# A change to a kernel

A Trainium2 kernel in raw Bass. Each change is traced through the code before it is run; then its result is given, and at the end why.

## The inputs

From the reference program:

~~~python
D_MODEL = 1024
BATCH = 1
SEQ = 256
DEPTH = 2
HEAD_DIM = 64
N_HEADS = D_MODEL // HEAD_DIM
N_HEADS_A = N_HEADS // 4
N_HEADS_B = N_HEADS // 4
N_HEADS_C = N_HEADS - N_HEADS_A - N_HEADS_B
WIDTH_A = N_HEADS_A * HEAD_DIM
WIDTH_B = N_HEADS_B * HEAD_DIM
WIDTH_C = N_HEADS_C * HEAD_DIM
DIFF_DIM = HEAD_DIM // 2
ROPE_THETA = 500000.0
ROPE_FRACTION = 4
Q_BLOCK = 128
MOBA_BLOCK = 256
MOBA_TOPK = 3
MOBA_Q_CHUNK = 32
DILATED_PATTERNS = ((128, 1), (512, 4), (2048, 16))
SW_BLOCK = 128
D_FF = ((8 * D_MODEL // 3 + 255) // 256) * 256
CONV_WIDTH = 3
EPS = 1e-6
NEG_INF = -1e30
DEPTH_2 = 1
SSM_WIDTH = D_MODEL // 2
SSM_GROUP = 16
SSM_GROUPS = SSM_WIDTH // SSM_GROUP
SSM_STATE = 64
DT_MIN = 1e-3
DT_MAX = 1e-1
ATTN_HEADS = 8
ATTN_KV_HEADS = 2
ATTN_WIDTH = ATTN_HEADS * HEAD_DIM
IDX_HEADS = 8
IDX_DIM = 32
TOPK_MAX = 256
ROPE_THETA_2 = 10000.0
NEG_BIG = -1e30
PEER_HEADS = 8
PEER_KEYS = 128
PEER_EXPERTS = PEER_KEYS * PEER_KEYS
PEER_KEY_DIM = 128
PEER_TOPK = 16
def setup_inputs(seed=0):
    out = dict(first_inputs(seed))
    for name, value in second_inputs(seed + 1).items():
        if name != "x":
            out[name + "_2"] = value
    return out
def setup_inputs(seed=0):
    import zlib
    import numpy as np
    out = dict(_drawn_inputs(seed))
    spreads = {}
    factors = {'a_re_2': 200.0,
     'norm_f_g_2': 22.961,
     'a_im_2': 32.4,
     'log_dt_2': 34.992,
     'b_re_2': 35.432,
     'b_im_2': 35.992,
     'c_re_2': 38.952,
     'c_im_2': 38.976}
    for name, (base, spread) in spreads.items():
        noise = np.random.default_rng([zlib.crc32(name.encode()), seed]).standard_normal(out[name].shape)
        drawn = base * np.exp(spread * noise) if base else spread * noise
        out[name] = __import__('jax').numpy.asarray(drawn.astype(out[name].dtype))
    for name, factor in factors.items():
        out[name] = (out[name] * factor).astype(out[name].dtype)
    return out
~~~

## The kernel

This version passes the check below. Parts that the changes do not touch are left out, as marked.

~~~python
import math
from contextlib import ExitStack
import numpy as np
import concourse.bass as bass
from concourse import mybir
F32 = mybir.dt.float32
F32R = mybir.dt.float32r
I32 = mybir.dt.int32
U32 = mybir.dt.uint32
BF16 = mybir.dt.bfloat16
ALU = mybir.AluOpType
ACTF = mybir.ActivationFunctionType
# ... lines 13 to 25 left out
K_ID, K_IOTA, K_MC, K_MD, K_CA, K_SA, K_CI, K_SI, K_INV, K_T = 0, 128, 256, 768, 1280, 1344, 1408, 1440, 1472, 1484
# ... lines 27 to 38 left out
    def up(self, *events):
        self.n += self.step
        for ev in events:
            self.values[ev] = self.n
        return self.sem
class Engine:
    def __init__(self, e, counting):
        self.e, self.counting, self.met = e, counting, {}
    def wait_ge(self, signal, *events):
        if not events:
            value = signal.n
        elif self.counting:
            value = 0
        else:
            value = max(signal.values[ev] for ev in events)
        if value > self.met.get(signal.name, 0):
            self.met[signal.name] = value
            self.e.wait_ge(signal.sem, value)
class Count:
    def then_inc(self, sem, n):
        return self
# ... lines 60 to 68 left out
def program(nc, x_d, pos_d, consts_d, smalls_d, win_d, wout_d, wup_d, wdown_d, rows_d, wu_d, wqkv_d, wqk_d, wga_d, wsm_d,
            wglu_d, wsu_d, wau_d, wout2_d, wpq_d, keys_d, ut_d, vt_d, out_d, spill_d):
    with ExitStack() as ctx:
# ... lines 72 to 75 left out
        ids = scoped(ctx, "ids", 128)
# ... lines 77 to 79 left out
        hw, sel_s = scoped(ctx, "hw", 2304), scoped(ctx, "sel_s", 2304)
# ... lines 81 to 85 left out
        con_s = scoped(early, "con", 1664)
# ... lines 87 to 105 left out
        proj = scoped(sc_2, "proj", 2128)[:, :].rearrange("p (t n) -> p t n", t=2)
# ... lines 107 to 109 left out
        BT = scoped(sc_2, "BT", 1024)[:, :].rearrange("p (j i s) -> p j i s", j=2, i=4)
        cw = scoped(sc_2, "cw", 1024)[:, :]
        gy = scoped(sc_2, "gy", 1024)[:, :].rearrange("p (i t) -> p i t", i=4)
# ... lines 113 to 121 left out
        banks = [ctx.enter_context(nc.psum_tensor(f"bank{i}", [128, 512], F32)) for i in range(8)]
        def signal(name, step=1):
            return Signal(ctx.enter_context(nc.semaphore(name)), name, step)
        pe_out, act_out, dve_out, pool_out = [signal(n) for n in ("pe_out", "act_out", "dve_out", "pool_out")]
# ... lines 126 to 131 left out
        plan, first = [], {}
# ... lines 133 to 138 left out
        for L in range(DEPTH):
            stage(("row", "n", L), [(rows_d[L], 1024, False)])
            stage(("win", L), sum([quarters(win_d[L, n]) for n in range(6)], []))
# ... lines 142 to 144 left out
            stage(("wdown", L), [(wdown_d[L, f], 1024, True) for f in range(NTILE)])
# ... lines 146 to 166 left out
        held, halves_of, before, halved = [], [], {}, {}
# ... lines 168 to 181 left out
        normed = [first["wup", L] for L in range(DEPTH)] + [first["win", 1], first["wpq"]]
        lower = []
        for i in range(n_units):
            if i < 6:
                lower.append("pd"[i % 2])
            elif first["ut"] <= i < first["ut"] + J_GATE:
# ... lines 188 to 194 stand in the diff
            elif i >= first["ut"]:
                lower.append("dp"[i % 2])
            elif i >= first["wpq"]:
                lower.append("dp"[i % 2])
            elif i in (first["wout2"] + 5, first["wout2"] + 7):
                lower.append("d")
            elif i >= first["wglu"]:
                lower.append("p")
            else:
                L = 0 if i < first["row", "n", 1] else 1
                if first["row", "n", L] + 7 <= i < first["wdown", L] - 5 and not (L == 0 and i < first["win", 0] + 6):
                    lower.append("ddp"[i % 3])
                elif first["wdown", L] <= i < first["wdown", L] + 6:
                    lower.append("p")
                elif first["wdown", L] + 6 <= i < first["wdown", L] + NTILE:
# ... lines 210 to 238 left out
        def con(c, n):
            return con_s[:, c - 128:c - 128 + n]
# ... lines 241 to 247 left out
        iota = con(K_IOTA, 128)
        maskC = con(K_MC, 512).rearrange("p (t k) -> p t k", t=2)
        maskD = con(K_MD, 512).rearrange("p (t k) -> p t k", t=2)
# ... lines 251 to 261 left out
        dt_, xr, th, rr, fr = [stat(16) for _ in range(5)]
        sn, cn, sh, e1, kr, ki = [stat(16) for _ in range(6)]
        t16 = [stat(16) for _ in range(4)]
        lam = [stat(1) for _ in range(DEPTH)]
# ... lines 266 to 268 left out
        rlam = [stat(4) for _ in range(2)]
# ... lines 270 to 316 left out
        def pair_of(maps, c):
            return [i for i in (c, c + 1) if 0 <= i < len(maps) and maps[i]]
# ... lines 319 to 322 left out
        att2 = tab_s[:, 0:3072]
        kk_s, ki_s = tab_s[:, 4096:4608], tab_s[:, 4608:4864]
        rel = [sel_s[:, 0:1024].rearrange("p (h s) -> p h s", h=8), tab_s[:, 0:2048].rearrange("p (h s) -> p h s", h=8)]
        sc = [sel_s[:, 1024 + 256 * t:1280 + 256 * t] for t in range(2)]
        mask2 = [sel_s[:, 1536 + 256 * t:1792 + 256 * t] for t in range(2)]
        ya = tab_s[:, 3072:4096].rearrange("p (t n) -> p t n", t=2)
        ropeQ_tmp = [gates[:, 0, 1024:1664], gates[:, 1, 1024:1664], tab_s[:, 0:640], tab_s[:, 4096:4736]]
# ... lines 330 to 339 stand in the diff
        Br = [ssb[:, 1024 + 512 * j:1536 + 512 * j].rearrange("p (n c) -> p n c", n=16) for j in range(2)]
        tmpb = ssb[:, 2048:2560].rearrange("p (n c) -> p n c", n=16)
        Cr, nCi = cw[:, 0:512], cw[:, 512:1024]
        nCr = gy[:, 2:4, :].rearrange("p i t -> p (i t)")
        prod, *turned_z = [a.rearrange("p (a b t) -> p a b t", a=2, b=2) for a in (ssb[:, 0:1024], ssb[:, 1024:2048], ssv[:, 512:1536])]
# ... lines 345 to 348 left out
        srcs2 = [proj[:, :, 128 * j:128 * j + 128] for j in range(4)]
        srcs2 += [kk_s.rearrange("p (t c) -> p t c", t=2)[:, :, 128 * j:128 * j + 128] for j in range(2)]
        srcs2 += [proj[:, :, 768 + 128 * j:896 + 128 * j] for j in range(2)]
        srcs2 += [ki_s.rearrange("p (t c) -> p t c", t=2)]
        maps2 = []
        for t in range(2):
            for h in range(8):
                o = 64 * (h % 2)
                maps2.append((t + 1, qT2[o:o + 64, h // 2, tcols(t)], qT2[o:o + 64, 4 + h // 4, 0:128 * t + 128],
                              [proj[:, k, 640 + 64 * (h // 4):704 + 64 * (h // 4)] for k in range(2)],
# ... lines 359 to 368 left out
        S = RT(4096).rearrange("p (t n c) -> p t n c", t=2, n=16)
# ... lines 370 to 378 left out
        sel = RT(256).rearrange("p (a n) -> p a n", a=2)
# ... lines 380 to 393 left out
        bank_of = {}
        def ps(*item):
            return banks[bank_of[item]][:, :]
# ... lines 397 to 409 left out
        def sp(q):
            q.e.dma_start(x[:, 1, :], x_d[:, 1, :]).then_inc(x1_in.up("x"), 16)
            for i in range(n_units):
# ... lines 413 to 415 left out
                elif j is not None:
# ... lines 417 to 423 left out
        def pe(p):
            emptied = [None] * 8
            turn = [0]
            def rot(of=range(8)):
                turn[0] += 1
                return list(of)[turn[0] % len(of)]
            def claim(b):
                if emptied[b]:
                    p.wait_ge(emptied[b][0], *emptied[b][1:])
# ... lines 433 to 449 left out
            def turned(st, src, ncol, ts, after, of=range(8)):
                for t in ts:
                    for k0, n in parts(st, 0, ncol // 4):
                        b = rot(of)
                        claim(b)
                        p.wait_ge(*after(t, k0 // 4))
                        for k in range(n):
                            m = p.e.transpose(banks[b][:, k * 128:k * 128 + 128], src[:, t, (k0 + k) * 128:(k0 + k + 1) * 128], ids[:, :])
                        m.then_inc(pe_out.up(("T", st, t, k0)), 1)
                        bank_of["T", st, t, k0] = b
                        emptied[b] = (dve_out, ("hT", st, t, k0))
            def turned_whole(st, src, ts):
                for t in ts:
                    for q in range(2):
                        b = rot()
                        claim(b)
                        p.wait_ge(dve_out, ("nrm", st, t))
                        for k in range(4):
                            m = p.e.transpose(banks[b][:, k * 128:k * 128 + 128], src[:, t, (4 * q + k) * 128:(4 * q + k + 1) * 128], ids[:, :])
                        m.then_inc(pe_out.up(("T", st, t, q)), 1)
                        bank_of["T", st, t, q] = b
                        emptied[b] = (dve_out if q else act_out, ("hT", st, t, q))
            def by_tokens(tag, units, n_slabs, cw, nu, kper, off, ready, empties, of=range(8), skew=(), between=None, at=(0, 1), whole=hTw):
                for n in range(n_slabs):
                    bs = [rot(of), rot(of)]
# ... lines 475 to 477 left out
                    for h, t in order:
# ... lines 479 to 483 left out
                        if h == 0:
                            claim(b)
# ... lines 486 to 494 left out
                        if h == nu - 1:
                            bank_of[tag, n, t] = b
                            emptied[b] = empties(n, t)
                            m.then_inc(pe_out.up(("mm", tag, n, t), ("used", i) if t else None), 1)
                        elif t:
# ... lines 500 to 502 left out
            def by_features(tag, u0, n_slabs, kt, c2, off, ready, empties):
                for n in range(n_slabs):
                    i = u0 + n
                    unit(i)
                    for c in range(c2):
                        b = rot()
                        claim(b)
# ... lines 510 to 516 left out
                        bank_of[tag, c2 * n + c] = b
                        emptied[b] = empties(c2 * n + c)
                        m.then_inc(pe_out.up(("mm", tag, c2 * n + c), ("used", i) if c == c2 - 1 else None), 1)
            def run(gen):
                for _ in gen:
                    pass
# ... lines 523 to 532 left out
            def scores(tag, maps, c, ready):
                pair = pair_of(maps, c)
                for i in pair:
                    claim(score_bank(i))
                    ready(i)
                for i in pair:
# ... lines 539 to 541 left out
                    emptied[b] = (dve_out, ("msk", tag, i))
            def weights_turned(tag, maps, buf, c):
                for i in pair_of(maps, c):
                    b = turn_bank(c)
                    if i == c:
                        claim(b)
                    p.wait_ge(act_out, ("ex", tag, i))
                    for k in range(maps[i][0]):
                        o = 1024 + 256 * (i % NB) + 128 * k
                        m = p.e.transpose(banks[b][:, 256 * (i % 2) + 128 * k:256 * (i % 2) + 128 * k + 128], buf[:, o:o + 128], ids[:, :])
                    if i > c:
                        m.then_inc(pe_out.up(("eT", tag, c)), 1)
                        emptied[b] = (act_out if c // 2 % 2 else dve_out, ("eTc", tag, c))
            def weighted(tag, maps, buf, c, ready=None):
                for i in pair_of(maps, c):
# ... lines 557 to 560 left out
                    if oc == 0:
                        claim(ob)
                    mm(banks[ob][:, oc:oc + 64], [(buf[:, 2048 + 256 * (i % NB) + 128 * k:2176 + 256 * (i % NB) + 128 * k], v[k]) for k in range(nk)]
                       ).then_inc(pe_out.up(("pv", tag, i)), 1)
            def kept_streaming(n, b):
                claim(b)
                for k in range(n):
                    p.e.transpose(banks[b][:, 128 * (k % 4):128 * (k % 4) + 128], ids[:, :], ids[:, :])
            p.wait_ge(id_in, "id")
            turned(("n", 0), mix, 8, (0, 1), lambda t, q: (dve_out, ("nrm", ("n", 0), t, q)))
            for L in range(DEPTH):
# ... lines 572 to 575 left out
                def v_ready(i):
                    n = (1, 2, 4, 5)[maps1[i][8]]
                    p.wait_ge(dve_out, ("ev", "win", L, n, 0))
                    p.wait_ge(act_out, ("ev", "win", L, n, 1))
                def qk_turned(js, of=(0, 1)):
                    for j in js:
                        b = rot(of)
                        claim(b)
                        p.wait_ge(pool_out if j // 4 else dve_out, ("rope", L, j // 4))
                        for s in range(2):
                            for t in range(2):
                                m = p.e.transpose(banks[b][:, s * 256 + t * 128:s * 256 + t * 128 + 128], qkv[:, t, qk_cols[j + s]:qk_cols[j + s] + 128], ids[:, :])
                        m.then_inc(pe_out.up(("qkT", L, j)), 1)
                        bank_of["qkT", L, j] = b
                        emptied[b] = (act_out if j // 2 % 2 else dve_out, ("qkT", L, j))
                def out_turned(g, of):
                    b = rot(of)
                    claim(b)
                    p.wait_ge(dve_out, ("mix", L, g))
                    for k in range(2):
                        for t in range(2):
                            m = p.e.transpose(banks[b][:, k * 256 + t * 128:k * 256 + t * 128 + 128], mix[:, t, 256 * g + 128 * k:256 * g + 128 * k + 128], ids[:, :])
                    m.then_inc(pe_out.up(("mT", L, g)), 1)
                    bank_of["mT", L, g] = b
                    emptied[b] = (dve_out, ("mT", L, g))
                def att_steps_of(c):
# ... lines 602 to 605 left out
                    if i == 43:
                        emptied[maps1[i][6]] = (dve_out, ("mix", L, maps1[i][8]))
                def att_quad(m):
                    c = 4 * m
                    if m < 8:
                        for i in (c, c + 1):
                            claim(score_bank(i))
                        for i in range(c, c + 4):
                            qk_ready(i)
                        for i in range(c, c + 4):
                            lo, hi = score_at(maps1, i)
                            mm(banks[score_bank(i)][:, lo:hi], [maps1[i][1:3]]).then_inc(pe_out.up(("sc", ("a", L), i)), 1)
                            emptied[score_bank(i)] = (dve_out, ("msk", ("a", L), i))
# ... lines 619 to 623 left out
                    if i in (7, 15):
                        emptied[maps1[i][6]] = (dve_out, ("mix", L, DIFF, i // 8, "ps"))
                    if i in (23, 31):
                        emptied[maps1[i][6]] = (dve_out, ("mix", L, maps1[i][8]))
                def out_unit(j, halves, between=()):
                    n, h = WOUT[j]
                    i = first["wout", L] + j
                    for t in halves:
# ... lines 632 to 634 left out
                        if h == 0:
                            claim(b)
                        m = mm3(banks[b][:, :], [hT(("n",), 2 * h + k, tcols(t)) for k in range(2)], [unit_pair(i, k, 2, slice(0, 512)) for k in range(2)], h == 0, h == 3,
                                lambda k: p.wait_ge(dve_out, ("mT", L, h)))
                        if h == 3:
                            bank_of[("wout", L), n, t] = b
                            emptied[b] = (dve_out, ("xa", L, t, n))
                            m.then_inc(pe_out.up(("mm", ("wout", L), n, t), ("used", i) if t else None), 1)
                        elif t:
# ... lines 644 to 648 left out
                slabs = by_tokens(("win", L), range(first["win", L], n_units), 6, 512, 4, 2, 0, ready_tokens(("n", L)),
                                  lambda n, t: (act_out if t else dve_out, ("ev", "win", L, n, t)), of=slab_banks, skew=(0,),
                                  between=(lambda: turned(("n", 1), mix, 8, (1,), lambda t, q: (dve_out, ("nrm", ("n", 1), t, q)))) if L else None, at=(3, 0))
                for k in range(24):
                    next(slabs)
# ... lines 654 to 681 left out
                for f in range(NTILE):
                    b = rot()
                    claim(b)
# ... lines 685 to 690 left out
                    bank_of["up", L, f] = b
                    emptied[b] = (dve_out, ("conv", L, f, 1))
                acc = [[rot() for _ in range(2)] for _ in range(2)]
                for f, t in down_order:
                    i = first["wdown", L] + f
                    if t == 0:
                        unit(i)
                    for n in range(2):
                        b = acc[t][n]
                        if f == 0:
                            claim(b)
# ... lines 702 to 704 left out
                        if f == NTILE - 1:
                            bank_of["down", L, t, n] = b
                            emptied[b] = (dve_out, ("xd", L, t, n))
                            m.then_inc(pe_out.up(("down", L, t, n), ("used", i) if t and n else None), 1)
                        elif t and n:
# ... lines 710 to 713 left out
            kept_streaming(30, rot())
            turned_whole(("n", 2), hn2, (1, ))
            def input_unit(c, of):
                i, b = of_kind["u"][c], rot(of)
                unit(i)
                claim(b)
                for k in range(8):
                    whole_at(("n", 2), 0, k // 4)
                    whole_at(("n", 2), 1, k // 4)
                    m = p.e.matmul(banks[b][:, 0:256], unit_whole(i, k, 8, tcols(0)), hTw[:, k, ALLC], start=k == 0, stop=k == 7)
# ... lines 724 to 739 stand in the diff
                yield from by_tokens("wga", of_kind["g"], 3, 512, 4, 2, 0, ready_whole(("n", 2)), lambda n, t: (act_out, ("ev", "wga", n, t)), of=low)
                yield from by_tokens("wga3", of_kind["g"][12:], 1, 512, 4, 2, 0, ready_whole(("n", 2)), lambda n, t: (act_out, ("ev", "wga", 3, t)), of=(5, 6))
            fill = {"q": by_tokens("wqkv", of_kind["q"], 2, 512, 4, 2, 0, ready_whole(("n", 2)), lambda n, t: (act_out, ("ev", "wqkv", n, t)), of=low),
                    "k": by_tokens("wqk", of_kind["k"], 1, 40, 1, 8, 0, ready_whole(("n", 2)), lambda n, t: (act_out, ("ev", "wqk", n, t)), of=low),
                    "g": gates_projected()}
            def state_in(m):
                pair = (2 * m, 2 * m + 1)
                for n in pair:
                    claim(4 + n % 2)
                p.wait_ge(dve_out, ("BT", 0))
                p.wait_ge(act_out, ("BT", 1), ("ev", "u", m // 2))
                for j in range(2):
                    for n in pair:
                        b, o = 4 + n % 2, 32 * (n % 4)
                        s = mm(banks[b][:, 256 * j:256 * j + 256], [(BT[o:o + 32, j, n // 4, :], uT[o:o + 32, n // 4, :])])
                        if j == 1:
                            s.then_inc(pe_out.up(("bu", n)), 1)
                            bank_of["bu", n] = b
                            emptied[b] = (dve_out, ("prod", n))
            def state_out(m):
                pair = (2 * m, 2 * m + 1)
                yb = 6 + m // 2 % 2
                if m % 2 == 0:
                    claim(yb)
# ... lines 764 to 771 left out
                bank_of["ys", m // 2] = yb
                emptied[yb] = (dve_out, ("gy", m // 2))
            def queries_turned(j):
                b = rot(side)
                claim(b)
                if j < 4:
                    p.wait_ge(dve_out, "ropeQ")
                elif j == 4:
                    p.wait_ge(act_out, "dupK")
                elif j == 6:
# ... lines 782 to 785 left out
                for s in range(ns):
                    for t in range(2):
                        m = p.e.transpose(banks[b][:, s * 256 + t * 128:s * 256 + t * 128 + 128], srcs2[j + s][:, t, :], ids[:, :])
                m.then_inc(pe_out.up(("qT2", j)), 1)
                bank_of["qT2", j] = b
                emptied[b] = (act_out, ("qT2", j))
            def index_scores(i):
                pair = (i, i + 1)
                at = [rot(side), rot(side)]
                for b in at:
                    claim(b)
                p.wait_ge(act_out, ("qT2", 6), ("qT2", 8))
                for s in range(2):
                    for i, b in zip(pair, at):
                        t, h = idx_of[i]
                        nk, o = 128 * t + 128, 32 * h
                        m = mm(banks[b][:, nk * s:nk * s + nk], [(qT2[o:o + 32, 6 + s, tcols(t)], qT2[o:o + 32, 8, 0:nk])])
                        if s:
# ... lines 804 to 812 stand in the diff
                        next(fill[kind])
                    for j in Q_TURNS.get((m, f), ()):
                        queries_turned(j)
                    if (m, f) in IDX:
                        index_scores(IDX[m, f])
# ... lines 818 to 820 left out
            next(fill["g"])
            next(fill["g"])
            state_out(7)
            def glu(n):
                i, b = first["wglu"] + n, 7 - n
                unit(i)
                claim(b)
                p.wait_ge(act_out, "gelu")
                for c in range(2):
                    m = mm(banks[b][:, 256 * c:256 * c + 256], [(unit_whole(i, k, 4, tcols(c)), gy[:, k, :]) for k in range(4)])
                m.then_inc(pe_out.up(("used", i), ("glu", n)), 1)
                emptied[b] = (dve_out, ("glu", n))
            up = by_tokens("wsu", range(first["wsu"], n_units), 2, 512, 2, 2, 0, lambda t, k: p.wait_ge(dve_out, ("glu", k // 2)), lambda n, t: (dve_out, ("gs", n, t)), of=(6, 7), whole=gt2)
            def attention_up(t, n):
                b = 2 * t + n
                for h in range(2):
# ... lines 837 to 839 left out
                    if h == 0:
                        claim(b)
# ... lines 842 to 844 left out
                    if h == 1:
                        bank_of["wau", n, t] = b
                        emptied[b] = (dve_out, ("ga", n, t))
                        m.then_inc(pe_out.up(("mm", "wau", n, t), ("used", i) if t else None), 1)
                    elif t:
# ... lines 850 to 852 left out
            def ya_turned(t):
                b = 4 + t
                claim(b)
                p.wait_ge(dve_out, ("ya", t))
                for k in range(4):
                    m = p.e.transpose(banks[b][:, k * 128:k * 128 + 128], ya[:, t, k * 128:k * 128 + 128], ids[:, :])
                m.then_inc(pe_out.up(("T", "ya", t)), 1)
                emptied[b] = (act_out, ("hT", "ya", t))
            def me_turned(t):
                turned("me", gates, 8, (t, ), lambda t, q: (dve_out, ("me", 1, t)), of=range(8) if t else (0, 1, 6, 7, 0, 1, 6, 7))
            for c in range(0, 20, 2):
                scores("d", maps2, c, sel_ready)
                weights_turned("d", maps2, att2, c - 2)
                weighted("d", maps2, att2, c - 4)
                if c in (10, 18):
                    emptied[4 + c // 18] = (dve_out, ("ya", c // 18))
                if c in C_GATES:
                    next(fill["g"])
                if c == C_GLU:
                    run(fill["g"])
                    glu(0)
                    glu(1)
                if c in C_WSU:
                    next(up)
# ... lines 877 to 887 left out
            spare = rot()
# ... lines 889 to 893 left out
            for t in range(2):
                for n in range(0, 16, 4):
                    b = rot()
                    claim(b)
# ... lines 898 to 904 left out
                    bank_of["S", t, n] = b
                    emptied[b] = (act_out if n // 4 % 2 else dve_out, ("S", t, n))
            def hidden(j):
                i, b = first["ut"] + j, hid_bank(j)
                unit(i)
                claim(b)
                m = mm3(banks[b][:, 0:256], [unit_pair(i, k, 8, tcols(0)) for k in range(8)], [hT(("f", 2), k, ALLC) for k in range(8)], True, True, ready_both(("f", 2)))
                m.then_inc(pe_out.up(("used", i), ("hid", j)), 1)
                emptied[b] = (dve_out, ("HG", j)) if gated_before(j) else (act_out, ("H", j))
            def sel_turned(t):
                b = 2 + t
                claim(b)
                p.wait_ge(dve_out, ("picked", t))
                for j, src in enumerate((gt.rearrange("p h k -> p (h k)"), sel[:, 0, :], sel[:, 1, :])):
                    m = p.e.transpose(banks[b][:, j * 128:(j + 1) * 128], src, ids[:, :])
                m.then_inc(pe_out.up(("sel", t)), 1)
                emptied[b] = (dve_out, ("selG", t))
            def gates_of(g):
                b = gate_bank(g)
                claim(b)
# ... lines 925 to 930 left out
                emptied[b] = (dve_out, ("G", g))
            def down(js):
                for t in range(2):
                    for j in js:
# ... lines 935 to 938 left out
                        for n in range(2):
                            b = 4 + 2 * t + n
                            if j == 0:
                                claim(b)
# ... lines 943 to 946 left out
                            elif n and j == 127:
# ... lines 948 to 966 left out
        def act(a):
# ... lines 968 to 1012 left out
            def weights_copied(tag, maps, buf, c):
                if pair_of(maps, c) and c // 2 % 2:
                    a.wait_ge(pe_out, ("eT", tag, c))
                    do(*turned_pair(maps, buf, c), ACTF.Copy, ("eTc", tag, c))
            load(x[:, 0, :], x_d[:, 0, :], x0_in, "x")
            load(ids[:, :], consts_d[:, 0:128], id_in, "id")
# ... lines 1019 to 1021 left out
            stream_up_to(first["win", 0])
            load(con_s[:, 0:K_W - 128], consts_d[:, 128:K_W], con_in, "con")
            load(sml(0, S_W), smalls_d, sml_in, "sml")
            turned(("n", 0), (0, ), 2)
            stream_up_to(first["win", 0] + 1)
            turned(("n", 0), (1, ), 2)
            stream(0)
            for L in range(DEPTH):
# ... lines 1030 to 1037 left out
                def att_step(c):
                    for i in pair_of(maps1, c):
                        exps(("a", L), maps1, att, i)
                    weights_copied(("a", L), maps1, att, c - 2)
                def att_quad(m):
# ... lines 1043 to 1045 left out
                    weights_copied(("a", L), maps1, att, 4 * m - 2)
                for k in range(24):
                    if k == 0 and L:
                        turned(("n", 1), (1,), 2)
                    if k % 4 == 3:
                        a.wait_ge(pe_out, ("mm", ("win", L), k // 4, 1))
                        do(qkv[:, 1, k // 4 * 512:k // 4 * 512 + 512], ps(("win", L), k // 4, 1), ACTF.Copy, ("ev", "win", L, k // 4, 1))
                    qk_turned(QK_TURNS[L].get(k, ()))
                    stream(first["win", L] + k)
# ... lines 1055 to 1118 left out
                        do(cb[f % 4][half], ps("up", L, f)[:, 256 * half:256 * half + 256], ACTF.Identity, ("c", L, f, half), scale=col[:, 2:3], bias=col[:, 3:4])
# ... lines 1120 to 1140 left out
            a.wait_ge(pe_out, ("used", first["wdown", 1] + NTILE - 1))
# ... lines 1142 to 1150 left out
            a.wait_ge(pe_out, ("BT", 1))
            do(BT[:, 1], quad(ps("BT", 1)), ACTF.Copy, ("BT", 1))
            a.wait_ge(dve_out, ("phase", 1))
            do(tab_half[1], tab_half[1], ACTF.Sin, ("tab", 1), scale=SIN_SCALE)
            def queries():
                for n in range(2):
                    for h in range(4):
                        if h == 3:
                            for t in range(2):
                                a.wait_ge(pe_out, ("mm", "wqkv", n, t))
                                do(proj[:, t, n * 512:(n + 1) * 512], ps("wqkv", n, t), ACTF.Copy, ("ev", "wqkv", n, t))
# ... lines 1162 to 1174 left out
                                do(gates[:, t, n * 512:(n + 1) * 512], ps(*tag), ACTF.Sigmoid if n < 3 else ACTF.Copy, ("ev", "wga", n, t))
# ... lines 1176 to 1185 left out
            fill = {"q": queries(), "k": index_queries(), "g": gates_projected()}
            for m, f in [(m, f) for m in range(8) for f in range(len(FILL[m]))]:
                if (m, f) == (N_ROPE + 1, 1):
# ... lines 1189 to 1191 left out
                    a.wait_ge(dve_out, "ropeQ")
# ... lines 1193 to 1206 left out
            a.wait_ge(dve_out, ("gy", 3))
# ... lines 1208 to 1211 left out
            for c in range(0, 20, 2):
# ... lines 1213 to 1218 left out
                if c == C_GLU:
# ... lines 1220 to 1222 left out
                    for n in range(2):
                        a.wait_ge(pe_out, ("glu", n))
# ... lines 1225 to 1248 left out
                    do(S[:, t, n:n + 4, :], quad(ps("S", t, n)), ACTF.Copy, ("S", t, n))
# ... lines 1250 to 1297 left out
        def dve(v):
# ... lines 1299 to 1308 left out
            def tt(out, a, b, op, ev=None, alone=False):
                if not alone:
                    v.wait_ge(dve_out)
                v.e.tensor_tensor(out, a, b, op).then_inc(dve_out.up(ev), 1)
# ... lines 1313 to 1363 left out
            def opening():
                v.wait_ge(pos_in, "pos")
                v.wait_ge(con_in, "con")
# ... lines 1367 to 1446 left out
            def rope(u, half, cos, sin, tmp, ev):
                n = 2 * u.shape[2] * half
                per = tmp[0].shape[1] // n
                ts4 = [tmp[i // per][:, i % per * n:(i % per + 1) * n].rearrange("p (t u f) -> p t u f", t=2, u=u.shape[2]) for i in range(4)]
                x1, x2 = u[:, :, :, 0:half], u[:, :, :, half:2 * half]
                cb_ = cos.unsqueeze(2).broadcast_to([128, 2, u.shape[2], half])
                sb_ = sin.unsqueeze(2).broadcast_to([128, 2, u.shape[2], half])
                tt(ts4[0], x1, cb_, ALU.mult)
                tt(ts4[1], x2, sb_, ALU.mult, alone=True)
                tt(ts4[2], x2, cb_, ALU.mult, alone=True)
                tt(ts4[3], x1, sb_, ALU.mult, alone=True)
                tt(x1, ts4[0], ts4[1], ALU.subtract)
                tt(x2, ts4[2], ts4[3], ALU.add, ev)
            def masked(tag, maps, buf, i):
                nk, mask, scale, b = maps[i][0], maps[i][4], maps[i][5], score_bank(i)
                lo, hi = score_at(maps, i)
                v.wait_ge(pe_out, ("sc", tag, last_score(maps, i)))
                if held_by(maps, i) is not None:
                    v.wait_ge(act_out, ("ex", tag, held_by(maps, i)))
                v.e.tensor_tensor_reduce(buf[:, 256 * (i % NB):256 * (i % NB) + 128 * nk], banks[b][:, lo:hi], mask, -scale, 3e38, ALU.add, ALU.min,
                                         mx[:, i:i + 1]).then_inc(dve_out.up(("msk", tag, i)), 1)
            def weights_copied(tag, maps, buf, c):
                if pair_of(maps, c) and c // 2 % 2 == 0:
                    v.wait_ge(pe_out, ("eT", tag, c))
                    copy(*turned_pair(maps, buf, c), ("eTc", tag, c), alone=True)
# ... lines 1472 to 1498 left out
            stream_up_to(first["win", 0])
# ... lines 1500 to 1502 left out
            for L in range(DEPTH):
# ... lines 1504 to 1534 left out
                def att_step(c):
                    for i in pair_of(maps1, c):
                        masked(("a", L), maps1, att, i)
                    weights_copied(("a", L), maps1, att, c - 2)
# ... lines 1539 to 1541 left out
                def att_quad(m):
                    if m < 8:
                        for i in range(4 * m, 4 * m + 4):
                            masked(("a", L), maps1, att, i)
                    weights_copied(("a", L), maps1, att, 4 * m - 4)
# ... lines 1547 to 1549 left out
                    for _ in range(4):
                        for g in later:
                            next(g, None)
# ... lines 1553 to 1564 left out
                for k in range(24):
                    if k == 0 and L:
                        turned(("n", 1), (1,), 2)
                        v.wait_ge(pe_out, ("mm", ("win", L), 0, 0))
                        copy(qkv[:, 0, 0:512], ps(("win", L), 0, 0), ("ev", "win", L, 0, 0), alone=True)
                    elif k == 0 or k % 4 == 3 and k > 3:
                        v.wait_ge(pe_out, ("mm", ("win", L), k // 4, 0))
                        copy(qkv[:, 0, k // 4 * 512:k // 4 * 512 + 512], ps(("win", L), k // 4, 0), ("ev", "win", L, k // 4, 0), alone=True)
                    if L == 0 and k in OPENING:
                        next(opening_, None)
                    qk_turned(QK_TURNS[L].get(k, ()))
                    stream(first["win", L] + k)
                    if L == 0 and k in STATES:
                        next(constants_, None)
                    if k == 3:
                        v.wait_ge(act_out, "cosP", ("ev", "win", L, 0, 1))
                        rope(view[DIFF], 4, cosp[:, :, 0:4], sinp[:, :, 0:4], spare, ("rope", L, DIFF))
# ... lines 1582 to 1617 left out
                for f in range(NTILE):
# ... lines 1619 to 1622 left out
                        bank = ps("up", L, f)[:, 256 * half:256 * half + 256]
# ... lines 1624 to 1626 left out
                    if L == 0 and f >= 2:
                        next(constants_, None)
                tables = phase_tables(L)
                for f, t in down_order:
                    if f >= 3:
                        next(tables, None)
                    if t and (L or f < NTILE - 1):
                        stream(first["wdown", L] + f)
                    if f == NTILE - 1:
# ... lines 1636 to 1655 left out
                        else:
# ... lines 1657 to 1660 left out
                            if t:
                                stream(first["wdown", L] + f)
# ... lines 1663 to 1670 left out
            tt(Br[0], Bb[0], krb, ALU.mult)
            tt(tmpb, Bb[1], kib, ALU.mult)
            tt(Br[0], Br[0], tmpb, ALU.subtract)
            tt(Br[1], Bb[1], krb, ALU.mult)
            tt(tmpb, Bb[0], kib, ALU.mult)
            tt(Br[1], Br[1], tmpb, ALU.add, "Br")
# ... lines 1677 to 1679 left out
            v.wait_ge(pe_out, ("BT", 0))
            copy(BT[:, 0], quad(ps("BT", 0)), ("BT", 0), alone=True)
            def skipped(n):
                i = n // 4
                v.wait_ge(pe_out, ("ys", n))
                stt(gy[:, i, :], uT[:, i, :], dsk[:, i:i + 1], ps("ys", i)[:, 0:256], ALU.mult, ALU.add, ("gy", i))
            def chosen():
                for t in range(2):
                    s_, m_ = sc[t][:, 0:128 * t + 128], mask2[t][:, 0:128 * t + 128]
                    for h in range(8):
                        r, wcol = rel[t][:, h, :], proj[:, t, 1056 + h:1057 + h]
# ... lines 1691 to 1705 left out
                    tt(m_, m_, maskC[:, t, 0:128 * t + 128], ALU.add, ("sel", t))
            choice = chosen()
# ... lines 1708 to 1721 left out
                for j in range(2):
                    v.wait_ge(dve_out, ("w", n, j))
                    v.e.tensor_tensor_scan(z[:, j, :], rr[:, n:n + 1].broadcast_to([128, 256]), w_in[:, j, :], 0.0, ALU.mult, ALU.add
                                           ).then_inc(dve_out.up(("z", n)), 1)
            product(0)
# ... lines 1727 to 1743 stand in the diff
            def gated_slab(tag, which, n, t):
                sl = gates[:, t, which * 1024 + n * 512:which * 1024 + (n + 1) * 512]
                v.wait_ge(pe_out, ("mm", tag, n, t))
                tt(sl, ps(tag, n, t)[:, :], sl, ALU.mult, ("ga" if which else "gs", n, t))
                if which:
                    s0 = gates[:, t, n * 512:(n + 1) * 512]
                    tt(s0, s0, sl, ALU.add, ("me", n, t))
# ... lines 1751 to 1767 stand in the diff
                if c in (10, 18):
                    t = c // 18
                    r = rden[:, 8 * t:8 * t + 8]
                    v.wait_ge(act_out, ("ex", "d", 8 * t + 7))
                    reciprocal(r, den[:, 8 * t:8 * t + 8])
# ... lines 1773 to 1791 left out
                    copy(S[:, t, n:n + 4, :], quad(ps("S", t, n)), ("S", t, n), alone=True)
# ... lines 1793 to 1805 left out
            def routing(t):
# ... lines 1807 to 1816 left out
                if t:
                    v.wait_ge(pe_out, ("sel", t - 1))
# ... lines 1819 to 1827 left out
                for c, pp in ((0, pa), (1, pb)):
# ... lines 1829 to 1832 left out
                    reduce_sum(sel[:, c, :].rearrange("p (h k) -> p h k", h=8), oh)
# ... lines 1834 to 1838 left out
            def sel_turned(t):
                bank = banks[2 + t]
                v.wait_ge(pe_out, ("sel", t))
# ... lines 1842 to 1865 left out
            for j in range(128):
                if j in J_SEL:
                    for _ in steps:
                        pass
# ... lines 1870 to 1872 left out
                next(steps, None)
                if j % 5 == 4:
                    next(steps, None)
# ... lines 1876 to 1911 left out
        def pool(g):
# ... lines 1913 to 1920 left out
            def tt(out, a, b, op, ev=None, alone=False):
                if not alone:
                    g.wait_ge(pool_out)
                g.e.tensor_tensor(out, a, b, op).then_inc(pool_out.up(ev), 1)
# ... lines 1925 to 1937 left out
            def rope(u, half, cos, sin, tmp, ev):
                n = 2 * u.shape[2] * half
                per = tmp[0].shape[1] // n
                ts4 = [tmp[i // per][:, i % per * n:(i % per + 1) * n].rearrange("p (t u f) -> p t u f", t=2, u=u.shape[2]) for i in range(4)]
                x1, x2 = u[:, :, :, 0:half], u[:, :, :, half:2 * half]
                cb_ = cos.unsqueeze(2).broadcast_to([128, 2, u.shape[2], half])
                sb_ = sin.unsqueeze(2).broadcast_to([128, 2, u.shape[2], half])
                tt(ts4[0], x1, cb_, ALU.mult)
                tt(ts4[1], x2, sb_, ALU.mult)
                tt(ts4[2], x2, cb_, ALU.mult)
                tt(ts4[3], x1, sb_, ALU.mult)
                tt(x1, ts4[0], ts4[1], ALU.subtract)
                tt(x2, ts4[2], ts4[3], ALU.add, ev)
# ... lines 1951 to 1955 left out
            for L in range(DEPTH):
# ... lines 1957 to 1960 left out
                for k in range(24):
                    if k < 23:
                        stream(first["win", L] + k)
                    if k in ROPES and ROPES[k] != DIFF:
                        g.wait_ge(dve_out, ("ev", "win", L, k // 4, 0), ("rope", L, DIFF))
                        g.wait_ge(act_out, "cosP", ("ev", "win", L, k // 4, 1))
                        rope(view[ROPES[k]], 8, cosp[:, :, 4:12], sinp[:, :, 4:12], spare, ("rope", L, ROPES[k]))
                    if k == 23:
                        stream(first["win", L] + k)
# ... lines 1970 to 1991 left out
                for f, t in down_order:
# ... lines 1993 to 2000 left out
                    if t:
                        stream(first["wdown", L] + f)
                stream(first["row", "n", 1] if L == 0 else first["row", "g"])
            stream(first["row", "n", 2])
            for n in range(16):
# ... lines 2006 to 2012 left out
                if n == 2 * N_ROPE + 1:
# ... lines 2014 to 2017 left out
                    cosA = con(K_CA, 64).rearrange("p (t f) -> p t f", t=2)
                    sinA = con(K_SA, 64).rearrange("p (t f) -> p t f", t=2)
                    g.wait_ge(act_out, ("ev", "wqkv", 1, 1))
# ... lines 2021 to 2048 left out
        def _(e):
            sp(Engine(e, False))
        @block.scalar
        def _(e):
            act(Engine(e, False))
        @block.vector
        def _(e):
            dve(Engine(e, False))
        @block.tensor
        def _(e):
            pe(Engine(e, False))
        @block.gpsimd
        def _(e):
# ... lines 2062 to 2081 left out
    for rot, o in ((8, 0), (16, 4)):
# ... lines 2083 to 2115 left out
    up = np.asarray(i["w_up"]).reshape(DEPTH, 8, 128, 2, NTILE, 128)
# ... lines 2117 to 2164 left out
~~~

## The check

Each version is built for the chip and then run in the instruction-level simulator with its race detector on. The run must end, and the outputs must be finite and agree with the reference within bounds. A version can fail by a data race, a semaphore race, a deadlock, NaN or inf, wrong values, a read of memory that it has not written, or a refusal by the build. The simulator fills memory that was never written with NaN and refuses most reads of bytes that still belong to an earlier tile.

## Change 1, to the kernel above

~~~diff
--- before.py
+++ after.py
@@ -188,7 +188,7 @@
                 lower.append("p")
             elif first["ut"] <= i < first["vt"]:
                 lower.append("d")
-            elif i in (first["win", 1] + 1, first["win", 1] + 3):
+            elif i in (first["win", 1], first["win", 1] + 3, first["wdown", 0] + 3, first["wdown", 0] + 5):
                 lower.append("d")
             elif any(u <= i < u + 4 for u in normed):
                 lower.append("p")
@@ -330,10 +330,10 @@
         ropeI_tmp = [gates[:, 0, 1664:1952], gates[:, 1, 1664:1952], tab_s[:, 640:928], tab_s[:, 4736:5024]]
         ropeK_tmp = [gates[:, 0, 1536:1664], gates[:, 1, 1536:1664], tab_s[:, 928:1056], tab_s[:, 5024:5152]]
         N_ROPE, N_REL = 2, 7
-        Q_TURNS = {(3, 1): (8, 6), (3, 2): (0, 2), (4, 0): (4, )}
+        Q_TURNS = {(3, 1): (8, 6), (3, 2): (0, 2), (5, 2): (4, )}
         idx_of = [(t, h) for t in range(2) for h in range(4)]
         IDX = {(4, 0): 0, (4, 1): 2, (5, 0): 4, (5, 1): 6}
-        CHOICE = {8: 2, 9: 4, 10: 3, 11: 3, 12: 3, 13: 3, 14: 3, 15: 3}
+        CHOICE = {9: 4, 10: 3, 11: 3, 12: 1, 13: 3, 14: 3, 15: 3}
         C_GATES, C_GLU, C_WSU, C_WAU = (0, 2), 4, (6, 8, 12, 14), 16
         gt2 = ssb[:, 0:1024].rearrange("p (c t) -> p c t", c=4)
         Bb = [ssb[:, 512 * j:512 * j + 512].rearrange("p (n c) -> p n c", n=16) for j in range(2)]
@@ -724,16 +724,18 @@
                 m.then_inc(pe_out.up(("mm", "u", c), ("used", i)), 1)
                 bank_of["u", c] = b
                 emptied[b] = (act_out, ("ev", "u", c))
+            def b_turned():
+                for j in range(2):
+                    b = 6 + j
+                    claim(b)
+                    p.wait_ge(dve_out, "Br")
+                    for i in range(4):
+                        m = p.e.transpose(banks[b][:, i * 128:(i + 1) * 128], Br[j][:, 4 * i:4 * i + 4, :].rearrange("p n c -> p (n c)"), ids[:, :])
+                    m.then_inc(pe_out.up(("BT", j)), 1)
+                    bank_of["BT", j] = b
+                    emptied[b] = (act_out if j else dve_out, ("BT", j))
             input_unit(0, range(8))
-            for j in range(2):
-                b = rot()
-                claim(b)
-                p.wait_ge(dve_out, "Br")
-                for i in range(4):
-                    m = p.e.transpose(banks[b][:, i * 128:(i + 1) * 128], Br[j][:, 4 * i:4 * i + 4, :].rearrange("p n c -> p (n c)"), ids[:, :])
-                m.then_inc(pe_out.up(("BT", j)), 1)
-                bank_of["BT", j] = b
-                emptied[b] = (act_out if j else dve_out, ("BT", j))
+            turn[0] += 2
             low, side = [0, 1, 2, 3], (2, 3)
             def gates_projected():
                 low[:] = [0, 1]
@@ -804,9 +806,13 @@
                             m.then_inc(pe_out.up(("idx", i)), 1)
                             bank_of["idx", i] = b
                             emptied[b] = (act_out, ("rel", i))
+            next(fill["q"])
+            b_turned()
             state_in(0)
             for m in range(8):
                 for f, kind in enumerate(FILL[m]):
+                    if (m, f) == (0, 0):
+                        continue
                     if kind == "u":
                         input_unit((m + 1) // 2, low if m < 2 else side)
                     else:
@@ -1727,17 +1733,17 @@
             for n in range(16):
                 products_summed(n)
                 scanned(n)
+                if n == 2 * N_ROPE + 1:
+                    cosA = con(K_CA, 64).rearrange("p (t f) -> p t f", t=2)
+                    sinA = con(K_SA, 64).rearrange("p (t f) -> p t f", t=2)
+                    v.wait_ge(act_out, ("ev", "wqkv", 1, 1))
+                    rope(proj[:, :, 0:512].rearrange("p t (u d) -> p t u d", d=64), 32, cosA, sinA, [w[:, 0:512] for w in ropeQ_tmp], "ropeQ")
                 if n < 15:
                     product(n + 1)
                 if n < 2:
                     ts(x[:, n, :], mix[:, n, :], rstg[:, n:n + 1], None, ALU.mult, None)
                 if n % 4 == 1 and n > 1:
                     skipped(n - 2)
-                if n == 2 * N_ROPE + 1:
-                    cosA = con(K_CA, 64).rearrange("p (t f) -> p t f", t=2)
-                    sinA = con(K_SA, 64).rearrange("p (t f) -> p t f", t=2)
-                    v.wait_ge(act_out, ("ev", "wqkv", 1, 1))
-                    rope(proj[:, :, 0:512].rearrange("p t (u d) -> p t u d", d=64), 32, cosA, sinA, [w[:, 0:512] for w in ropeQ_tmp], "ropeQ")
                 for _ in range(CHOICE.get(n, 0)):
                     next(choice)
             skipped(15)
@@ -1751,17 +1757,19 @@
             v.wait_ge(act_out, "gelu")
             for c in range(0, 20, 2):
                 if c == 8:
-                    for _ in choice:
-                        pass
-                for i in pair_of(maps2, c):
-                    masked("d", maps2, att2, i)
-                weights_copied("d", maps2, att2, c - 2)
-                if c < 8:
-                    next(choice, None)
+                    v.wait_ge(dve_out, ("sel", 1))
                 if c == C_GLU + 2:
                     for n in range(2):
                         v.wait_ge(act_out, ("glu", n))
                         tt(gt2[:, 2 * n:2 * n + 2, :], gy[:, 2 * n:2 * n + 2, :], banks[7 - n][:, :].rearrange("p (c t) -> p c t", c=2), ALU.mult, ("glu", n))
+                for i in pair_of(maps2, c):
+                    masked("d", maps2, att2, i)
+                weights_copied("d", maps2, att2, c - 2)
+                if c < 6:
+                    next(choice, None)
+                elif c == 6:
+                    for _ in choice:
+                        pass
                 if c in (C_WSU[1] + 2, C_WSU[3] + 2):
                     for t in range(2):
                         gated_slab("wsu", 0, (c - C_WSU[1]) // 6, t)
~~~

### Trace

1. Hunks, in order.
 - `lower`: units win1+0, wdown0+3 and wdown0+5 go to "d", where win1+3 already was; win1+1 goes back to "p" through `normed`.
 - Tables: `Q_TURNS` moves turn 4 from (4,0) to (5,2); `CHOICE` loses 8:2 and cuts 12 from 3 to 1.
 - PE: the BT transposes move into `b_turned`, on fixed banks 6 and 7; `turn[0] += 2` replaces two `rot()` calls.
 - PE: one `next(fill["q"])` now precedes `b_turned()` and `state_in(0)`, and (0,0) is skipped.
 - DVE: the n = 5 rope moves ahead of `product(6)` and `skipped(3)`.
 - DVE attention: `choice` is drained at the end of c = 6 instead of at c = 8; the `gt2` products move ahead of `masked` at c = 6.

2. Unit owners. Before, wdown0+3 and +5 met `first["wdown", L] <= i < ... + 6` and were "p"; win1+0 met `normed` and was "p". Does each new owner visit these units? DVE has `stream(first["wdown", L] + f)` in the down loop and `stream(first["win", L] + k)` in the win loop. Pool has the same calls. "d" was already legal for win1+1, so a win1 unit in that window was already reached from DVE. The lookahead of `stream` is left out. Nothing printed puts a consumer of these units ahead of its owner.

3. Banks of `b_turned`. The old code took two `rot()` banks over eight; the new code takes 6 and 7. Does someone hold those banks? `claim(b)` waits on `emptied[b]`, the last recorded reader. After it, `emptied[6] = (dve_out, ("BT", 0))` and `emptied[7] = (act_out, ("BT", 1))`. The next users are `state_out` with `yb = 6 + m // 2 % 2`, which claims. The readers use `ps("BT", j)`, which follows `bank_of`. No bank can collide with an unfinished reader.

4. If `input_unit(0, range(8))` lands on bank 6 or 7, `claim` waits for ACT's ("ev","u",0). That hangs only if ACT waits for ("BT",1) before it evacuates u 0. ACT lines 1142 to 1150 stand before `a.wait_ge(pe_out, ("BT", 1))` and are left out. PE issues u 0 first, so an evacuation in PE order gives no cycle.

5. The rotation. Old: u 0 took turn T+1, BT took T+2 and T+3, and q started at T+4. New: u 0 takes T+1, `+= 2` gives T+3, and q again starts at T+4 on `low`. The q banks are unchanged, and `low` stays in 0 to 3 until `gates_projected` starts.

6. The early q step. PE now runs one step of wqkv slab 0 before `b_turned`. Its unit must be loaded without help from anything behind BT. DVE's next PE wait is `v.wait_ge(pe_out, ("BT", 0))`; Pool's loop follows `stream(first["row", "n", 2])`. Whether the first q unit is streamed before those waits is in left-out lines. The step itself needs only hTw of ("n",2), as `input_unit(0)` already does. ACT's `queries()` evacuates only at h = 3, so its first step has no instruction to match. The `continue` at (0,0) avoids a second step, provided `FILL[0][0]` is "q"; `FILL` is left out. This is a possible but not a shown hang.

7. Turn 4 at (5,2). Does index 2 exist in `FILL[5]`? (5,1) is in `IDX` and (3,2) is in `Q_TURNS`; the printed work (8 q steps, 1 k, three u, most of the 16 g steps) needs about 24 places over eight m, three each. That is consistent with index 2. The source is `kk_s`, tab_s 4096:4608, written before ACT's "dupK". Later writers are rel[1] in 0:2048, att2 in 0:3072 and ya in 3072:4096, so the source survives. `index_scores` waits only for turns 6 and 8. The `side` banks shift, but each is claimed.

8. The rope. It writes 512 columns each of gates[0], gates[1], tab_s[0:512] and tab_s[4096:4608]. The old place followed `skipped(3)`, whose wait `("ys", 3)` proved the early states finished. Does the move lose an order against Pool's reads of the tables? Only `skipped(3)` and product(6)'s waits are lost; `products_summed(5)` and `scanned(5)` still precede. If the tables hold 256 columns per state in each half, 0:512 concerns states 0 and 1, and `scanned(5)` must already respect reuse of the z buffers for later states. The layout and those waits are left out; no printed read remains unordered.

9. A new hang from the rope's `("ev", "wqkv", 1, 1)` wait needs that q slab to depend on product(6) or `skipped(3)`. Pool's block at n = 5 waits for the same event, and PE's turns 0 and 2 at (3,2) wait on "ropeQ", so q must be finished by m = 3. Nothing printed ties slab 1 to bank release by state 6; the q banks are `low`. It closes on the printed lines.

10. `CHOICE`. Old sum: 2+4+18 = 24. New: 4+3+3+1+3+3+3 = 20. Then attention takes steps at c = 0, 2 and 4, and drains at 6. att2 shares tab_s with rel[1]: scores of i%4 lie in 0:1024 (heads 0 to 3) and exps in 1024:2048 (heads 4 to 7). Is rel[1] wholly read within 20 steps? The yields are in left-out lines 1691 to 1705. With one step per head, 16 go to heads, leaving 4 for finishing t = 0, which masked at c = 0 also needs. If t = 0 needs more than 4, the later heads would read overwritten bytes. The printed lines do not show it.

11. The drain. t = 1 maps start at i = 8. The drain at the end of c = 6 issues ("sel",1) before `v.wait_ge(dve_out, ("sel", 1))` at c = 8, so the wait names an increment already issued on the same queue. It cannot hang.

12. `gt2` before `masked(6)`. PE issues glu at c = 4, after scores(4); ACT applies its Sigmoid in place at `c == C_GLU`. Both need only masked up to i = 5, already issued on DVE. PE's wsu waits for ("glu", k//2), now sooner. No cycle appears.

13. Weighing. The riskiest new access is rel[1] under att2 with 20 steps, closed only if the hidden yields fit; next is the early q step. Neither is shown to fail; the printed waits and claims cover the rest. The forecast is a pass with moderate doubt.

Verdict before the run: it passes the check (chance of passing: 66 in 100).

### Result

The version passed the check. It also gave the right result on a Trainium2 chip.

## Why change 1 passed

A near version failed with a data race:

~~~text
RaceCondition: Single-core race (core 0)
READ(sel_s) without proper synchronization with prior op WRITE(sel_s) which is DVE instruction #1001, but this READ is only synchronized with DVE instructions through #1000.
Prior Instruction I-5757 : DVE TensorTensor wait:S[dve_out]>=782 out=[dt.float32@sel_s_set+1792:[[2304, 128], [1, 256]]] in=[dt.float32@sel_s_set+1792:[[2304, 128], [1, 256]], dt.float32@con_set+384:[[1664, 128], [1, 256]]] op=AluOpType.add  update:S[dve_out]++1
[cut]
~~~

From that version to this one:

~~~diff
--- before.py
+++ after.py
@@ -1758,6 +1758,5 @@
             for c in range(0, 20, 2):
                 if c == 8:
-                    for _ in choice:
-                        pass
+                    v.wait_ge(dve_out, ("sel", 1))
                 if c == C_GLU + 2:
                     for n in range(2):
@@ -1767,6 +1766,9 @@
                     masked("d", maps2, att2, i)
                 weights_copied("d", maps2, att2, c - 2)
-                if c < 8:
+                if c < 6:
                     next(choice, None)
+                elif c == 6:
+                    for _ in choice:
+                        pass
                 if c in (C_WSU[1] + 2, C_WSU[3] + 2):
                     for t in range(2):
~~~

The place most easily broken is `masked("d", maps2, att2, i)` at c = 8. There i = 8 is the first row of t = 1, and its mask is likely `mask2[1]`, sel_s columns 1792:2048. The last write of those bytes is `tt(m_, m_, maskC[:, t, 0:128 * t + 128], ALU.add, ("sel", t))`. `masked` waits only on `pe_out` and `act_out`, never on `dve_out`.

The near version drained `choice` at c = 8 directly before that read. Its message names the write: sel_s+1792, 256 columns, with con+384, which is `maskC` for t = 1. The reader was synchronised only through #1000, and the write is #1001. The reader is not named; it is likely `masked` at i = 8.

This version drains at the end of c = 6 and adds `v.wait_ge(dve_out, ("sel", 1))`, which covers the write.

In the kernel before change 1, the `gt2` `tt` at c = 6 stood after `next(choice, None)`, and its `v.wait_ge(dve_out)` likely covered the mask (the yields are not printed). The change moved `gt2` ahead and gave `choice` four fewer steps before the c loop.

The rule is in the message, and the Trainium skill's VectorE page agrees: program order does not make a same-engine read after write safe.

The trace in hindsight. Step 11 came closest to deciding it: it quoted the new wait, but tested it only for a hang. It never asked what orders `masked` at i = 8 after the mask write, which was the real risk. Step 12 likewise tested the moved `gt2` only for a cycle and missed that its `tt` carries a `dve_out` wait. 

Steps 2, 4, 6, 7, 8 and 10 rested on left-out lines; the counts 24 and 20 in step 10 are right. The pass settles, for the simulator, the doubts over the early q step, the index (5,2), the moved rope and rel[1] under att2. The separate chip run gave the right result.

To carry over. When an instruction that waits on its own engine's whole count is moved ahead of others, or a generator is drained later, list which later reads relied on that wait; VectorE program order alone does not cover a read after a write.
